# A change to a kernel

A Trainium2 kernel in raw Bass for eight cores. Each change is traced through the code before it is run; then its result is given, and at the end why.

## The inputs

From the reference program:

~~~python
D_MODEL = 1024
BATCH = 16
SEQ = 256
DEPTH = 1
DEC_BATCH = 8
DEC_SEQ = 1024
PAST_LEN = 512
GRID_W = 64
N_DIFF_HEADS = 6
DIFF_HEAD_DIM = 64
DIFF_V_DIM = 2 * DIFF_HEAD_DIM
N_FOURIER_HEADS = 4
FOURIER_HEAD_DIM = 64
D_FOURIER = N_FOURIER_HEADS * FOURIER_HEAD_DIM
D_ATTN = N_DIFF_HEADS * DIFF_V_DIM
D_MIX = D_FOURIER + D_ATTN
D_QK = N_DIFF_HEADS * 2 * DIFF_HEAD_DIM
D_IN = D_FOURIER + 2 * D_QK + D_ATTN
D_FF = 2816
CONV_W = 3
ROPE_THETA = 10000.0
EPS = 1e-6
Q_BLOCK = 128
def setup_inputs(seed: int = 0) -> dict:
    key = jax.random.key(seed)
    ks = jax.random.split(key, 26)
    f32 = jnp.float32
    def nrm(k, shape, s):
        return jax.random.normal(k, shape, f32) * s
    return {
        'x_prompt': nrm(ks[0], (BATCH, SEQ, D_MODEL), 1.0),
        'x_sample': nrm(ks[1], (DEC_BATCH, DEC_SEQ, D_MODEL), 1.0),
        'cache_k': nrm(ks[2], (DEC_BATCH, DEPTH, N_DIFF_HEADS, PAST_LEN, 2, DIFF_HEAD_DIM), 1.0),
        'cache_v': nrm(ks[3], (DEC_BATCH, DEPTH, N_DIFF_HEADS, PAST_LEN, DIFF_V_DIM), 1.0),
        'c': nrm(ks[4], (DEC_BATCH, D_MODEL), 1.0),
        'c_ctx': nrm(ks[5], (D_MODEL,), 1.0),
        'norm1_g': 1.0 + nrm(ks[6], (DEPTH, D_MODEL), 0.02),
        'norm2_g': 1.0 + nrm(ks[7], (DEPTH, D_MODEL), 0.02),
        'w_ada': nrm(ks[8], (DEPTH, D_MODEL, 6 * D_MODEL), 0.5 * D_MODEL ** -0.5),
        'b_ada': nrm(ks[9], (DEPTH, 6 * D_MODEL), 0.02),
        'w_in': nrm(ks[10], (DEPTH, D_MODEL, D_IN), D_MODEL ** -0.5),
        'q_norm_g': 1.0 + nrm(ks[11], (DEPTH, DIFF_HEAD_DIM), 0.02),
        'k_norm_g': 1.0 + nrm(ks[12], (DEPTH, DIFF_HEAD_DIM), 0.02),
        'lam_q1': nrm(ks[13], (DEPTH, DIFF_HEAD_DIM), 0.1),
        'lam_k1': nrm(ks[14], (DEPTH, DIFF_HEAD_DIM), 0.1),
        'lam_q2': nrm(ks[15], (DEPTH, DIFF_HEAD_DIM), 0.1),
        'lam_k2': nrm(ks[16], (DEPTH, DIFF_HEAD_DIM), 0.1),
        'subln_g': 1.0 + nrm(ks[17], (DEPTH, DIFF_V_DIM), 0.02),
        'w_out': nrm(ks[18], (DEPTH, D_MIX, D_MODEL), D_MIX ** -0.5),
        'w_gate': nrm(ks[19], (DEPTH, D_MODEL, D_FF), D_MODEL ** -0.5),
        'w_up': nrm(ks[20], (DEPTH, D_MODEL, D_FF), D_MODEL ** -0.5),
        'conv_w': nrm(ks[21], (DEPTH, CONV_W, D_FF), CONV_W ** -0.5),
        'conv_b': nrm(ks[22], (DEPTH, D_FF), 0.02),
        'w_down': nrm(ks[23], (DEPTH, D_FF, D_MODEL), D_FF ** -0.5),
    }
~~~

## The kernel

This version passes the check below. Parts that the changes do not touch are left out, as marked.

~~~python
import numpy as np
import ml_dtypes
import concourse.bass as bass
import concourse.mybir as mybir
from concourse.bass_utils import run_bass_kernel_spmd
from contextlib import ExitStack
F32 = mybir.dt.float32
BF16 = mybir.dt.bfloat16
AF = mybir.ActivationFunctionType
ALU = mybir.AluOpType
D = 1024
H = 6
DFF = 2816
NFC = DFF // 128
# ... lines 15 to 17 left out
NTOK = 1536
NV = 171
V_BADA, V_N1, V_N2, V_CS, V_CC, V_CW, V_CB, V_QG, V_KG, V_SG = 0, 48, 56, 64, 72, 80, 146, 168, 169, 170
def build_nc():
    nc = bass.Bass("TRN2", target_bir_lowering=False)
    def din(name, shape, dt=F32):
        return nc.dram_tensor(name, list(shape), dt, kind="ExternalInput").ap()
    def dout(name, shape, dt=F32):
        return nc.dram_tensor(name, list(shape), dt, kind="ExternalOutput").ap()
# ... lines 27 to 31 left out
    w_ada = din("w_ada", [24, 128, 8, 256])
# ... lines 33 to 46 left out
    with es:
# ... lines 48 to 51 left out
        ps_all = es.enter_context(nc.psum_tensor("ps_all", [128, 4096], F32))
        def bank(i, n=512, off=0):
            return ps_all[:, i * 512 + off: i * 512 + off + n]
        vec = sb("vec", [128, NV])
        cbf = sb("cbf", [128, 4, 128], BF16)
        blk64, ones_bf, ident, perm = cbf[:, 0, :], cbf[:, 1, :], cbf[:, 2, :], cbf[:, 3, :]
        mods = sb("mods", [128, 6, 8, 2])
        G1 = sb("G1", [128, 8, 2])
        G2 = sb("G2", [128, 8, 2])
        sT = sb("sT", [128, 8, 2], BF16)
        lam_t = sb("lam_t", [128, 8])
        lamb = sb("lamb", [128, 256])
        epsc = sb("epsc", [128, 1])
        tmp16 = sb("tmp16", [128, 3, 16])
        dftc = sb("dftc", [128, 256], BF16)[:]
# ... lines 67 to 73 stand in the diff
            for s_ in shape[1:]:
                n *= s_
            if dt == F32:
                assert off + 4 * n <= ARENA_BYTES
                ap = arena[:, off // 4: off // 4 + n]
            else:
                assert off + 2 * n <= ARENA_BYTES
                ap = arena[:, off // 4: off // 4 + n // 2].bitcast(BF16)
            if len(shape) == 3:
                ap = ap.rearrange("p (a b) -> p a b", a=shape[1])
            elif len(shape) == 4:
                ap = ap.rearrange("p (a b c) -> p a b c", a=shape[1], b=shape[2])
            return ap
        x = [carve(b * 16384, [128, 8, 512]) for b in range(3)]
        hT = carve(49152, [128, 8, NTOK], BF16)
        mixT = hT
        wa0 = [carve(R0 + q * 4096, [128, 8, 256], BF16) for q in range(8)]
# ... lines 91 to 97 stand in the diff
        xfT = carve(R0 + 55584, [128, 2, NTOK], BF16)
        win_slots = [carve(R0 + 61728 + i * 8192, [128, 8, 512], BF16) for i in range(3)]
        sq_r = [carve(R0 + 86304 + i * 1024, [128, 512], BF16) for i in range(2)]
        qnb_r = [carve(R0 + 88352 + i * 1024, [128, 512], BF16) for i in range(2)]
        ln_r = [carve(R0 + 90400 + i * 2048, [128, 512]) for i in range(2)]
        qn_r = [carve(R0 + 94496 + i * 2048, [128, 512]) for i in range(2)]
        t1_r = [carve(R0 + 98592 + i * 2048, [128, 512]) for i in range(2)]
        ropeT = carve(R0 + 102688, [128, 2, 1024])
        cosT, sinT = ropeT[:, 0, :], ropeT[:, 1, :]
        vst_r = [carve(R0 + 113024 + i * 3072, [128, 768]) for i in range(2)]
        kst_r = [carve(R0 + 119168 + i * 2048, [128, 512]) for i in range(2)]
        kT_cache = carve(R0 + 123264, [128, 6, 512], BF16)
        V_cache = carve(R0 + 61728, [128, 4, 6, 130], BF16)
# ... lines 111 to 115 left out
        OS = [carve(oS + i * 4128, [128, 8, 129]) for i in range(2)]
# ... lines 117 to 128 left out
        rs = [carve(oS + i * 128 + 96, [128, 4]) for i in range(2)]
        tsc = [carve(oS + i * 128 + 112, [128, 4]) for i in range(2)]
# ... lines 131 to 142 stand in the diff
        wd = [carve(R0 + o_, [128, NFC, 128], BF16) for o_ in wd_off]
        neglam = lam_t[:, 5:6]
        sgs = lam_t[:, 6:7]
        d_vec, d_cbf, d_lamb = [sem("d_" + n) for n in ("vec", "cbf", "lamb")]
        d_x = [sem("d_x%d" % i) for i in range(3)]
        d_wa0 = [sem("d_wa0_%d" % i) for i in range(8)]
        d_wa1 = [sem("d_wa1_%d" % i) for i in range(4)]
        d_win = [sem("d_win%d" % i) for i in range(3)]
        d_rope, d_dftc, d_dftp, d_dfts, d_vc, d_wout, d_ck = [
            sem("d_" + n) for n in ("rope", "dftc", "dftp", "dfts", "vc", "wout", "ck")]
# ... lines 153 to 160 left out
        ada_mm = sem("ada_mm")
        ada_ev = sem("ada_ev")
        s_G = sem("s_G")
# ... lines 164 to 190 left out
        f2_mm = sem("f2_mm")
# ... lines 192 to 195 left out
        av_mm = sem("av_mm")
# ... lines 197 to 211 left out
        f_ok = sem("f_ok")
        op_mm = sem("op_mm")
        x1_ok = sem("x1_ok")
        sq2_ok = sem("sq2_ok")
        ss2_mm = sem("ss2_mm")
        ln2_ok = sem("ln2_ok")
        rs2_ok = sem("rs2_ok")
        xn2_ok = sem("xn2_ok")
        h2_d = sem("h2_d")
        h2_a = sem("h2_a")
        g_mm = sem("g_mm")
        u_mm = sem("u_mm")
        t1_a = sem("t1_a")
# ... lines 225 to 229 left out
        order = [(m, b) for b in range(3) for m in range(4)] + [(m, b) for m in range(4, 14) for b in range(3)]
        order = [mb for mb in order if mb[0] < 2] + [mb for mb in order if mb[0] >= 2]
# ... lines 232 to 239 stand in the diff
        def rope_no(u):
            return sum(1 for x_ in range(6, u) if order[x_][1] < 2)
# ... lines 242 to 248 left out
        groups = []
        for hh in range(H):
            groups.append(("s", hh, 0))
            groups.append(("p", hh, 1024))
        for hh in range(H):
            groups.append(("s", hh, 512))
        NG = len(groups)
        aun = []
        for gi, (kind, hh, q0) in enumerate(groups):
# ... lines 258 to 260 left out
        NA = len(aun)
        pairs = [(0, 1), (2, 3)]
        av_at = []
        end_step = [0] * NG
        u_next = 0
        while u_next < NA:
            t = len(av_at)
            here = []
            while u_next < NA and u_next <= t - 2 and len(here) < (2 if t - u_next > 2 else 1):
                gi, ti, first, last = aun[u_next]
                if first and gi > 0 and t < end_step[gi - 1] + 2:
                    break
                if last:
                    end_step[gi] = t
                here.append(u_next)
                u_next += 1
# ... lines 277 to 288 stand in the diff
                return kT_own[:, hh, 1024 + 256 * p_ + ti * 128: 1024 + 256 * p_ + (ti + 1) * 128]
            if ti >= 8:
                return kT_cache[:, hh, (ti - 8) * 128:(ti - 7) * 128]
            return kT_own[:, hh, ti * 128:(ti + 1) * 128]
        def v_tile(g, ti, qb):
            kind, hh, q0 = groups[g]
            if kind == "p":
# ... lines 296 to 308 left out
        def pe_program(h):
            def ada_part(j, slots, landed, done, bk):
                for qq in range(4):
                    h.wait_ge(landed[qq], done)
                    for c2 in range(2):
                        c = 2 * qq + c2
                        for k in range(8):
                            ins = h.matmul(bank(bk, 2, 2 * c), slots[qq][:, k, c2 * 128:(c2 + 1) * 128], sT[:, k, :], start=(k == 0), stop=(k == 7))
                    ins.then_inc(ada_mm, 1)
            def sumsq1(b):
                h.wait_ge(sq1_ok, 2 * b + 2)
                for k in range(8):
                    ins = h.matmul(bank(b), ones_bf, sq1[:, k, :], start=(k == 0), stop=(k == 7))
                ins.then_inc(ss1_mm, 1)
# ... lines 323 to 329 left out
            for t in range(NU + 4):
# ... lines 331 to 348 left out
                step = units[t]
                if step[0] == "q":
                    m, b, u = step[1:]
# ... lines 352 to 360 left out
                        h.wait_ge(qn_ok, u - 8)
                    for k in range(8):
# ... lines 363 to 378 stand in the diff
                    h.wait_ge(v_eva, i - 1)
                    h.wait_ge(v_evd, i - 1)
                for k in range(8):
                    h.matmul(bank(B6, 256), hT[:, k, i * 128:(i + 1) * 128], win_slots[0][:, k, 256:512], start=(k == 0), stop=(k == 7))
                for k in range(8):
                    ins = h.matmul(bank(B7), hT[:, k, i * 128:(i + 1) * 128], win_slots[1][:, k, :], start=(k == 0), stop=(k == 7))
                ins.then_inc(v_mm, 1)
# ... lines 386 to 388 left out
            for i in range(12):
# ... lines 390 to 396 left out
                for fc in range(2):
                    ins = h.matmul(bank(i % 4, 256, fc * 256), xfT[:, fc, i * 128:(i + 1) * 128], dftc, start=True, stop=True)
                ins.then_inc(fu_mm, 1)
# ... lines 400 to 402 left out
            for n, (fc, tiles, table, ns, tok0, c0, ncol) in enumerate(f2):
# ... lines 404 to 410 left out
                for jl, j in enumerate(tiles):
                    for cs in range(2):
                        ins = h.matmul(bank(n % 4, ncol), u_tok[:, j, fc * 256 + cs * 128: fc * 256 + cs * 128 + 128],
# ... lines 414 to 423 stand in the diff
            def scores(t):
                g, ti, first, last = aun[t]
                kind, hh, q0 = groups[g]
# ... lines 427 to 429 left out
                halves = [(0, 0, 512)] if kind == "s" else [(0, 0, 256), (1, 256, 256)]
                for p_, c0, n in halves:
                    kt = k_tile(g, ti, p_)
                    q = qT[:, hh, q0 + c0:q0 + c0 + n]
                    h.matmul(bank(pr[0], n, c0), kt[0:64, :], q[0:64, :], start=True, stop=True)
                    ins = h.matmul(bank(pr[1], n, c0), kt[64:128, :], q[64:128, :], start=True, stop=True)
                ins.then_inc(qk_mm, 1)
            def weighted_values(u):
                g, ti, first, last = aun[u]
                E = E_r[u % NE]
                h.wait_ge(e_ok, u + 1)
                for r in range(8):
# ... lines 442 to 444 left out
                    ins = h.matmul(o_region(r), E[:, r // 4, qb * 128:(qb + 1) * 128], v_tile(g, ti, qb),
                                   start=first and r % 3 == 0, stop=last, skip_group_check=True)
                    if last and r in (2, 5):
                        ins.then_inc(o_mm, 1)
                ins.then_inc(av_mm, 1)
# ... lines 450 to 452 left out
            h.wait_ge(f2_eva, 4)
            h.wait_ge(f2_evd, 4)
# ... lines 455 to 496 stand in the diff
                        h.wait_ge(uT_ok, 3 * (f - 2) + b + 2)
                for k in range(8):
# ... lines 499 to 518 stand in the diff
                for b in range(3):
                    up_block(f, b)
            for j in range(24):
# ... lines 522 to 527 left out
                for f in range(NFC):
# ... lines 529 to 532 left out
                    ins = h.matmul(bank(down_bank(j)), wd[d_][:, f, :], uT[:, f, b * 512:(b + 1) * 512], start=(f == 0), stop=(f == NFC - 1))
                ins.then_inc(dn_mm, 1)
        def down_bank(j):
            return (6 * NFC + j) % 8
        def act_program(h):
            cond = vec[:, V_CS:V_CS + 16]
            h.wait_ge(d_vec, 16)
            h.activation(out=tmp16[:, 0, :], in_=cond, func=AF.Exp, scale=-1.0).then_inc(s_cexp, 1)
            h.wait_ge(s_eps, 1)
            def rstd_of(b):
                h.wait_ge(ss1_mm, b + 1)
                h.activation(out=rstd1[b], in_=bank(b), func=AF.Ln, scale=1.0 / D, bias=epsc[:]).then_inc(ln1_ok, 1)
                h.wait_ge(ln1_ok, b + 1)
                h.activation(out=rstd1[b], in_=rstd1[b], func=AF.Exp, scale=-0.5).then_inc(rs1_ok, 1)
            def h_odd(b):
                cnd = 0 if b < 2 else 1
                h.wait_ge(xn_ok, b + 1)
                if b == 0:
                    h.wait_ge(s_G, 1)
                    h.wait_ge(ada_ev, 2)
                for k in range(5, 8):
                    h.activation(out=hT[:, k, b * 512:(b + 1) * 512], in_=xn[b][:, k, :], func=AF.Identity,
                                 scale=G1[:, k, cnd:cnd + 1], bias=mods[:, 0, k, cnd:cnd + 1]).then_inc(h_a, 1)
# ... lines 556 to 566 left out
            for t in range(NU + 4):
                c_ = q_unit(t - 2)
                if c_ and c_[0] >= 2:
# ... lines 570 to 577 left out
                    h.activation(out=ln_r[r], in_=ln_r[r], func=AF.Exp, scale=-0.5).then_inc(rs_ok, 1)
                s_ = q_unit(t - 1)
                if s_:
# ... lines 581 to 584 left out
                    else:
# ... lines 586 to 588 left out
                        h.activation(out=sq_r[u % 2], in_=bank(u % 3), func=AF.Square).then_inc(sq_ok, 1)
# ... lines 590 to 613 left out
                h.activation(out=u_tok[:, i, :], in_=bank(i % 4), func=AF.Copy).then_inc(fu_eva, 1)
            for n, (fc, tiles, table, ns, tok0, c0, ncol) in enumerate(f2):
# ... lines 616 to 621 stand in the diff
                h.wait_ge(qk_mm, t + 1)
                if t >= NE:
                    h.wait_ge(av_mm, t - NE + 1)
                h.activation(out=E.rearrange("p c n -> p (c n)"), in_=ps_all[:, pr[0] * 512: pr[0] * 512 + 1024],
                             func=AF.Exp, scale=0.125).then_inc(e_ok, 1)
                for g in range(NG):
                    if ln_at[g] == t:
                        h.wait_ge(f_vv, g + 1)
# ... lines 630 to 659 stand in the diff
                w1 = vec[:, V_CW + 22 + f:V_CW + 22 + f + 1]
                cb = vec[:, V_CB + f:V_CB + f + 1]
                t1 = t1f[f % 2]
                g0 = ffn_bank(f, 0)
                h.wait_ge(g_mm, 3 * f + 2)
                if f >= 2:
                    h.wait_ge(uT_ok, 3 * (f - 1))
                h.activation(out=t1[:, 0:1024], in_=ps_all[:, g0 * 512:g0 * 512 + 1024], func=AF.Identity, scale=w1, bias=cb).then_inc(t1_a, 1)
                h.wait_ge(g_mm, 3 * f + 3)
                h.activation(out=t1[:, 1024:1536], in_=bank(ffn_bank(f, 2)), func=AF.Identity, scale=w1, bias=cb).then_inc(t1_a, 1)
                h.wait_ge(cv_ok, 4 * f + 4)
                h.activation(out=t1, in_=t1, func=AF.Silu).then_inc(si_ok, 1)
        def dve_program(h):
            cond = vec[:, V_CS:V_CS + 16]
            h.memset(epsc[:], EPS).then_inc(s_eps, 1)
            h.wait_ge(s_cexp, 1)
            h.tensor_scalar(out=tmp16[:, 1, :], in0=tmp16[:, 0, :], scalar1=1.0, scalar2=None, op0=ALU.add).then_inc(s_pre, 1)
# ... lines 677 to 679 left out
            h.tensor_tensor(out=sT[:].rearrange("p k c -> p c k"), in0=cond.rearrange("p (c k) -> p c k", c=2),
                            in1=tmp16[:, 2, :].rearrange("p (c k) -> p c k", c=2), op=ALU.mult).then_inc(s_pre, 1)
# ... lines 682 to 684 left out
            h.tensor_tensor(out=lamjunk[:].rearrange("p (a b) -> p a b", a=2), in0=lv[:, :, 0, :], in1=lv[:, :, 1, :], op=ALU.mult).then_inc(s_pre, 1)
            h.wait_ge(s_pre, 4)
            h.tensor_reduce(out=lam_t[:, 0:2], in_=lamjunk[:].rearrange("p (a b) -> p a b", a=2), axis=mybir.AxisListType.X, op=ALU.add).then_inc(s_pre, 1)
            h.wait_ge(s_cexp, 2)
            h.tensor_tensor(out=lam_t[:, 4:5], in0=lam_t[:, 2:3], in1=lam_t[:, 3:4], op=ALU.subtract).then_inc(s_pre, 1)
            h.wait_ge(s_pre, 6)
            h.tensor_scalar(out=lam_t[:, 5:6], in0=lam_t[:, 4:5], scalar1=LAM_INIT, scalar2=-1.0, op0=ALU.add, op1=ALU.mult).then_inc(s_pre, 1)
# ... lines 692 to 698 stand in the diff
                h.wait_ge(ada_ev, evicted)
                h.scalar_tensor_tensor(out=Gm[:], in0=mods[:, j, :, :], scalar=1.0, in1=vec[:, vcol:vcol + 8].unsqueeze(2).to_broadcast([128, 8, 2]),
                                       op0=ALU.add, op1=ALU.mult).then_inc(s_G, 1)
            def xn_of(b):
                h.wait_ge(rs1_ok, b + 1)
                h.tensor_tensor(out=xn[b], in0=x[b], in1=rstd1[b].unsqueeze(1).to_broadcast([128, 8, 512]), op=ALU.mult).then_inc(xn_ok, 1)
            def h_even(b):
                cnd = 0 if b < 2 else 1
                h.wait_ge(xn_ok, b + 1)
                for k in range(5):
                    h.tensor_scalar(out=hT[:, k, b * 512:(b + 1) * 512], in0=xn[b][:, k, :], scalar1=G1[:, k, cnd:cnd + 1],
                                    scalar2=mods[:, 0, k, cnd:cnd + 1], op0=ALU.mult, op1=ALU.add).then_inc(h_d, 1)
# ... lines 711 to 714 left out
            h.wait_ge(s_G, 1)
            h.wait_ge(ada_ev, 2)
# ... lines 717 to 722 left out
            for t in range(NU + 4):
                d = q_unit(t - 4)
                if d and d[0] >= 2 and d[1] < 2:
# ... lines 726 to 732 left out
                    h.tensor_tensor(out=qn_r[r], in0=bank(5), in1=sinT[:, b * 512:(b + 1) * 512], op=ALU.mult).then_inc(t2_ok, 1)
                    h.wait_ge(t2_ok, w + 1)
                    h.tensor_tensor(out=dst[:, hh, b * 512:(b + 1) * 512], in0=t1_r[r], in1=qn_r[r], op=ALU.add).then_inc(qk_ok, 1)
                c_ = q_unit(t - 2)
                if c_ and c_[0] >= 2:
                    m, b, u = c_
                    r = u % 2
                    gcol = vec[:, V_QG:V_QG + 1] if m < 8 else vec[:, V_KG:V_KG + 1]
                    h.wait_ge(rs_ok, u - 5)
                    if b == 2 and m < 8:
                        h.scalar_tensor_tensor(out=qT[:, m - 2, 1024:1536], in0=bank(u % 3), scalar=gcol, in1=ln_r[r], op0=ALU.mult, op1=ALU.mult).then_inc(qn_ok, 1)
                    elif b == 2:
# ... lines 745 to 747 left out
                        h.scalar_tensor_tensor(out=kst_r[m % 2], in0=bank(u % 3), scalar=gcol, in1=ln_r[r], op0=ALU.mult, op1=ALU.mult).then_inc(qn_ok, 1)
                    else:
                        w = rope_no(u)
                        if rope_before(u) > 0:
                            h.wait_ge(qk_ok, rope_before(u))
# ... lines 753 to 761 stand in the diff
                h.wait_ge(v_mm, i + 1)
                if i < 8:
                    h.tensor_copy(out=V_own[:, i, 2:6, 0:128], in_=bank(B7).rearrange("p (h d) -> p h d", d=128)).then_inc(v_evd, 1)
                else:
# ... lines 766 to 769 left out
                    h.wait_ge(v_evd, i + 1)
# ... lines 771 to 777 stand in the diff
            for n, (fc, tiles, table, ns, tok0, c0, ncol) in enumerate(f2):
# ... lines 779 to 785 stand in the diff
                of = o.rearrange("p r d -> p (r d)")
                h.wait_ge(o_mm, 2 * g + 1)
                h.tensor_copy(out=of[:, 0:387], in_=bank(4, 387)).then_inc(o_ev, 1)
                h.wait_ge(o_mm, 2 * g + 2)
                h.tensor_copy(out=of[:, 387:774], in_=bank(5, 387)).then_inc(o_ev, 1)
                h.wait_ge(av_mm, u_last + 1)
# ... lines 792 to 797 stand in the diff
                h.tensor_tensor(out=rsq[s_], in0=rz[s_][:, 0:4], in1=rz[s_][:, 0:4], op=ALU.mult).then_inc(f_rsq, 1)
                h.wait_ge(f_rho, g + 1)
# ... lines 800 to 805 stand in the diff
                h.tensor_reduce(out=ssq[s_], in_=wsq, axis=mybir.AxisListType.X, op=ALU.add).then_inc(f_ss, 1)
                h.wait_ge(f_ss, g + 1)
                h.wait_ge(f_rsq, g + 1)
                h.tensor_tensor(out=vv[s_], in0=ssq[s_], in1=rsq[s_], op=ALU.mult).then_inc(f_vv, 1)
            def scaled(g):
                s_ = g % 2
                h.wait_ge(f_rs, g + 1)
                h.tensor_tensor(out=tsc[s_], in0=rs[s_], in1=rz[s_][:, 0:4], op=ALU.mult).then_inc(f_t, 1)
                h.wait_ge(f_t, g + 1)
                h.tensor_tensor(out=on_r[s_], in0=w_r[s_], in1=tsc[s_].unsqueeze(2).to_broadcast([128, 4, 128]), op=ALU.mult).then_inc(f_on, 1)
            def to_mix(g):
# ... lines 817 to 852 stand in the diff
                w0 = vec[:, V_CW + f:V_CW + f + 1]
                w2 = vec[:, V_CW + 44 + f:V_CW + 44 + f + 1]
# ... lines 855 to 859 left out
                h.scalar_tensor_tensor(out=t1[:, 1:1024], in0=gs[:, 0:1023], scalar=w0, in1=t1[:, 1:1024], op0=ALU.mult, op1=ALU.add).then_inc(cv_ok, 1)
                h.scalar_tensor_tensor(out=taps(t1, 1, 256), in0=gp[:, :, 0:255], scalar=w0, in1=taps(t1, 1, 256), op0=ALU.mult, op1=ALU.add).then_inc(cv_ok, 1)
                h.wait_ge(cv_ok, 4 * f + 1)
                h.scalar_tensor_tensor(out=t1[:, 0:1023], in0=gs[:, 1:1024], scalar=w2, in1=t1[:, 0:1023], op0=ALU.mult, op1=ALU.add).then_inc(cv_ok, 1)
                h.wait_ge(cv_ok, 4 * f + 2)
                h.scalar_tensor_tensor(out=taps(t1, 0, 255), in0=gp[:, :, 1:256], scalar=w2, in1=taps(t1, 0, 255), op0=ALU.mult, op1=ALU.add).then_inc(cv_ok, 1)
                h.wait_ge(si_ok, f + 1)
                for b in range(3):
                    h.wait_ge(u_mm, 3 * f + b + 1)
                    h.tensor_tensor(out=uT[:, f, b * 512:(b + 1) * 512], in0=t1[:, b * 512:(b + 1) * 512], in1=bank(ffn_bank(f, 3 + b)), op=ALU.mult).then_inc(uT_ok, 1)
            for j in range(24):
                d_, b = j // 3, j % 3
                cnd = 0 if b < 2 else 1
                h.wait_ge(dn_mm, j + 1)
# ... lines 874 to 886 stand in the diff
                h.dma_start(out=win_slots[g % 3], in_=w_in[g]).then_inc(d_win[g % 3], 16)
            for qq in range(4):
                h.dma_start(out=wa0[qq], in_=w_ada[4 + qq]).then_inc(d_wa0[qq], 16)
            for qq in range(4):
                h.dma_start(out=wa0[4 + qq], in_=w_ada[qq]).then_inc(d_wa0[4 + qq], 16)
# ... lines 892 to 915 stand in the diff
                h.dma_start(out=wg_r[f % NGU], in_=w_gate[f]).then_inc(d_gu[f % NGU], 16)
                h.dma_start(out=wu_r[f % NGU], in_=w_up[f]).then_inc(d_gu[f % NGU], 16)
            h.wait_ge(f_ok, NG)
            for f in range(NGU):
                load_gu(f)
            h.wait_ge(op_mm, 24)
# ... lines 922 to 925 left out
            for d_, f in ((2, 17), (3, 19), (4, 20), (5, 21)):
                h.wait_ge(u_mm, 3 * f + 3)
# ... lines 928 to 931 left out
        def sp_program(h):
            h.dma_start(out=vec[:], in_=vecT).then_inc(d_vec, 16)
# ... lines 934 to 973 left out
def _consts():
    bf = ml_dtypes.bfloat16
    blk = np.zeros((128, 128), np.float32)
# ... lines 977 to 1064 left out
~~~

## The check

Each version is built for the chip and then run in the instruction-level simulator with its race detector on. The run must end, and the outputs must be finite and agree with the reference within bounds. A version can fail by a data race, a semaphore race, a deadlock, NaN or inf, wrong values, a read of memory that it has not written, or a refusal by the build. The simulator fills memory that was never written with NaN and refuses most reads of bytes that still belong to an earlier tile.

## Change 1, to the kernel above

~~~diff
--- before.py
+++ after.py
@@ -67,7 +67,7 @@
         dftp = sb("dftp", [128, 2, 512], BF16)[:]
         lamjunk = sb("lamjunk", [128, 128])
         R0 = 73728
-        ARENA_BYTES = R0 + 129408
+        ARENA_BYTES = R0 + 131456
         arena = sb("arena", [128, ARENA_BYTES // 4])
         def carve(off, shape, dt=F32):
             n = 1
@@ -91,7 +91,6 @@
         sq1 = carve(R0 + 53248, [128, 8, 512], BF16)
         xn = [carve(R0 + o_, [128, 8, 512]) for o_ in (36864, 86304, 102688)]
         rstd1 = [carve(R0 + 119072 + b * 2048, [128, 512]) for b in range(3)]
-        wa1 = [carve(R0 + q * 4096, [128, 8, 256], BF16) for q in range(4)]
         V_own = carve(R0, [128, 12, 6, 130], BF16)
         qT = carve(R0 + 18720, [128, 6, NTOK], BF16)
         kT_own = carve(R0 + 37152, [128, 6, NTOK], BF16)
@@ -131,12 +130,16 @@
         oS += 256
         assert oS <= R0 + 104736
         wout = carve(R0 + 104736, [128, 8, D], BF16)
+        wa1 = [carve(R0 + o_, [128, 8, 256], BF16) for o_ in (113024, 117120, 104736, 108832)]
+        sq2e = [carve(R0 + o_, [128, 512], BF16) for o_ in [12480 + k * 1024 for k in range(6)] + [55584, 56608]]
+        rstd2e = [carve(R0 + 57632 + i * 2048, [128, 512]) for i in range(2)]
+        xn2e = [carve(R0 + o_, [128, 512]) for o_ in (121120, 129408)]
         uT = carve(R0, [128, NFC, NTOK], BF16)
         NGU = 6
         wg_r = [carve(R0 + 67584 + i * 4096, [128, 8, 128], BF16) for i in range(NGU)]
         wu_r = [carve(R0 + 67584 + i * 4096 + 2048, [128, 8, 128], BF16) for i in range(NGU)]
         sq2 = [carve(R0 + 92160 + i * 1024, [128, 512], BF16) for i in range(3)]
-        rstd2 = [carve(R0 + 95232 + i * 2048, [128, 512]) for i in range(2)]
+        rstd2 = rstd2e + [carve(R0 + 95232, [128, 512])]
         xn2 = [carve(R0 + 99328 + i * 2048, [128, 512]) for i in range(2)]
         t1f = [carve(R0 + 104448 + i * 6144, [128, NTOK]) for i in range(2)]
         wd_off = [116736, 122368, 67584 + 16896, 67584, 67584 + 5632, 67584 + 11264, 116736, 122368]
@@ -232,8 +235,6 @@
         units = []
         for u, (m, b) in enumerate(order):
             units.append(("q", m, b, u))
-            if (m, b) in ((5, 2), (7, 2), (9, 2), (11, 2)):
-                units.append(("ada", 2 + (m - 5) // 2))
         NU = len(units)
         def q_unit(i):
             return units[i][1:] if 0 <= i < NU and units[i][0] == "q" else None
@@ -277,12 +278,51 @@
             assert u_next >= min(t, NA) - NE + 2
             av_at.append(here)
         NSTEP = len(av_at)
-        LN_AFTER, TR_AFTER = 5, 9
+        LN_AFTER, TR_AFTER = 7, 11
         ln_at = [min(end_step[g] + LN_AFTER, NA - 1) for g in range(NG)]
-        tr_at = [end_step[g] + TR_AFTER for g in range(NG)]
+        tr_step, ada_step, op_step, ss_step = [0] * NG, [0] * 16, [0] * 16, [0] * 2
+        b7_users = []
+        mix_of = {2: [g for g in range(NG) if groups[g][0] == "p"][-1], 0: [g for g in range(NG) if groups[g][2] == 0][-1]}
+        n_tr, n_ada, n_op, t = 0, 0, 0, 0
+        b7_next = 0
+        while n_tr < NG or n_op < 18:
+            if t >= b7_next:
+                blk = 2 if n_op < 9 else 0
+                if n_tr < NG and t >= end_step[n_tr] + TR_AFTER:
+                    tr_step[n_tr] = t
+                    b7_users.append(("tr", n_tr))
+                    n_tr += 1
+                    b7_next = t + 2
+                elif n_ada < 16 and t >= 4 + 5 * n_ada:
+                    ada_step[n_ada] = t
+                    b7_users.append(("ada", n_ada))
+                    n_ada += 1
+                    b7_next = t + 2
+                elif n_op < 18 and n_ada == 16 and n_tr > mix_of[blk] and t >= tr_step[mix_of[blk]] + 2:
+                    if n_op % 9 == 8 and t < op_step[n_op - n_op // 9 - 1] + 5:
+                        t += 1
+                        continue
+                    if n_op % 9 == 8:
+                        ss_step[n_op // 9] = t
+                        b7_users.append(("ss", n_op // 9))
+                    else:
+                        op_step[n_op - n_op // 9] = t
+                        b7_users.append(("op", n_op - n_op // 9))
+                    b7_next = t + (5 if n_op % 9 == 8 else 3)
+                    n_op += 1
+            t += 1
+        b7_before = {b7_users[i]: b7_users[i - 1] for i in range(1, len(b7_users))}
+        ATT_STEPS = max(NSTEP, t + 3)
+        blocks = (2, 0, 1)
         fin_order = sorted([(end_step[g] + 0.5, "ev", g) for g in range(NG)]
+                           + [(end_step[g] + 0.6, "w", g) for g in range(NG)]
+                           + [(end_step[g] + 4.7, "sq", g) for g in range(NG)]
                            + [(end_step[g] + LN_AFTER + 1.5, "on", g) for g in range(NG)]
-                           + [(end_step[g] + TR_AFTER + 0.5, "mix", g) for g in range(NG)])
+                           + [(tr_step[g] + 0.5, "mix", g) for g in range(NG)]
+                           + [(ada_step[n] + 0.5, "ada", n) for n in range(16)]
+                           + [(ada_step[15] + 0.6, "g2", 0)]
+                           + [(op_step[j] + 2.5, "x1", j) for j in range(16)]
+                           + [(ss_step[0] + 5.5 + 1.5 * k, "h2", k) for k in range(8)])
         def k_tile(g, ti, p_):
             kind, hh, q0 = groups[g]
             if kind == "p":
@@ -363,16 +403,10 @@
                         ins = h.matmul(bank(u % 3), win_slots[g % 3][:, k, mc * 128:(mc + 1) * 128], hT[:, k, b * 512:(b + 1) * 512],
                                        start=(k == 0), stop=(k == 7))
                     ins.then_inc(pj_mm, 1)
-                else:
-                    j = step[1]
-                    h.wait_ge(ada_ev, j - 1 if j > 2 else 2)
-                    ada_part(j, wa1, d_wa1, 16 * (j - 1), 6 + j % 2)
             h.wait_ge(d_win[0], 32)
             h.wait_ge(d_win[1], 32)
             for i in range(12):
                 B6, B7 = (6, 7) if i % 2 == 0 else (3, 4)
-                if i == 0:
-                    h.wait_ge(ada_ev, 6)
                 if i == 1:
                     h.wait_ge(ln_ok, 36)
                 if i >= 2:
@@ -414,10 +448,44 @@
                                        table[:, jl, cs * ns + c0: cs * ns + c0 + ncol], start=(idx == 0), stop=(idx == 2 * len(tiles) - 1))
                         idx += 1
                 ins.then_inc(f2_mm, 1)
+            def bank7_free(user):
+                kind, n = b7_before.get(user, ("none", 0))
+                if kind == "tr":
+                    h.wait_ge(f_ok, n + 1)
+                if kind == "ada":
+                    h.wait_ge(ada_ev, 2 + n + 1)
+                if kind == "op":
+                    h.wait_ge(x1_ok, n + 1)
+                if kind == "ss":
+                    h.wait_ge(ln2_ok, n + 1)
+            def ada_quarter(n):
+                bank7_free(("ada", n))
+                h.wait_ge(d_wa1[n % 4], 16 * (n // 4 + 1))
+                for c2 in range(2):
+                    for k in range(8):
+                        ins = h.matmul(bank(7, 2, 2 * c2), wa1[n % 4][:, k, c2 * 128:(c2 + 1) * 128], sT[:, k, :], start=(k == 0), stop=(k == 7))
+                ins.then_inc(ada_mm, 1)
+            def out_proj(j, part):
+                b, m = blocks[j // 8], j % 8
+                if part == 0:
+                    bank7_free(("op", j))
+                    h.wait_ge(f_ok, mix_of[b] + 1)
+                    h.wait_ge(d_wout, 16)
+                for k in ((0, 1, 2), (3, 4, 5), (6, 7))[part]:
+                    ins = h.matmul(bank(7), wout[:, k, m * 128:(m + 1) * 128], mixT[:, k, b * 512:(b + 1) * 512], start=(k == 0), stop=(k == 7))
+                if part == 2:
+                    ins.then_inc(op_mm, 1)
+            def sumsq2_all(i, part):
+                if part == 0:
+                    bank7_free(("ss", i))
+                    h.wait_ge(sq2_ok, 8 * i + 8)
+                for k in ((0, 1, 2), (3, 4, 5), (6, 7))[part]:
+                    ins = h.matmul(bank(7), ones_bf, sq2e[k], start=(k == 0), stop=(k == 7))
+                if part == 2:
+                    ins.then_inc(ss2_mm, 1)
             def transposes(g):
                 h.wait_ge(f_on, g + 1)
-                if g > 0:
-                    h.wait_ge(f_ok, g)
+                bank7_free(("tr", g))
                 for qb in range(4):
                     ins = h.matmul(bank(7, 128, qb * 128), on_r[g % 2][:, qb, :], ident, start=True, stop=True)
                 ins.then_inc(f_tr, 1)
@@ -455,42 +523,42 @@
             h.wait_ge(v_cast, 4)
             h.wait_ge(s_ones, 2)
             h.wait_ge(d_vc, 16)
-            for t in range(max(NSTEP, tr_at[-1] + 1)):
+            for t in range(ATT_STEPS):
                 if t < NA:
                     scores(t)
                 if t < NSTEP:
                     for u in av_at[t]:
                         weighted_values(u)
-                for g in range(NG):
-                    if tr_at[g] == t:
-                        transposes(g)
-            def sumsq2(j):
-                h.wait_ge(sq2_ok, j + 1)
-                if j % 8 == 0 and j >= 16:
-                    h.wait_ge(ln2_ok, j // 8 - 1)
-                h.matmul(bank(4 + (j // 8) % 2), ones_bf, sq2[j % 3], start=(j % 8 == 0), stop=(j % 8 == 7)).then_inc(ss2_mm, 1)
+                if t in tr_step:
+                    transposes(tr_step.index(t))
+                if t in ada_step:
+                    ada_quarter(ada_step.index(t))
+                for part in range(3):
+                    if t - part in op_step:
+                        out_proj(op_step.index(t - part), part)
+                    if t - part in ss_step:
+                        sumsq2_all(ss_step.index(t - part), part)
+            def sumsq2(m):
+                h.wait_ge(sq2_ok, 16 + m + 1)
+                h.matmul(bank(6), ones_bf, sq2[m % 3], start=(m == 0), stop=(m == 7)).then_inc(ss2_mm, 1)
             h.wait_ge(f_ok, NG)
             h.wait_ge(e_ok, NA)
-            h.wait_ge(d_wout, 16)
-            for j in range(24):
-                b, m = j // 8, j % 8
-                if j >= 4:
-                    h.wait_ge(x1_ok, j - 3)
+            h.wait_ge(ln2_ok, 2)
+            for m in range(8):
+                if m >= 3:
+                    h.wait_ge(x1_ok, 16 + m - 2)
                 for k in range(8):
-                    ins = h.matmul(bank(j % 4), wout[:, k, m * 128:(m + 1) * 128], mixT[:, k, b * 512:(b + 1) * 512],
+                    ins = h.matmul(bank((1, 4, 7)[m % 3]), wout[:, k, m * 128:(m + 1) * 128], mixT[:, k, 512:1024],
                                    start=(k == 0), stop=(k == 7))
                 ins.then_inc(op_mm, 1)
-                if j >= 2:
-                    sumsq2(j - 2)
-            sumsq2(22)
-            sumsq2(23)
+                if m >= 2:
+                    sumsq2(m - 2)
             def gate_block(f, b):
                 h.wait_ge(d_gu[f % NGU], 32 * (f // NGU + 1))
                 if f == 0:
-                    h.wait_ge(h2_d, 4 * b + 4)
-                    h.wait_ge(h2_a, 4 * b + 4)
-                    h.wait_ge(x1_ok, 24)
-                    h.wait_ge(ln2_ok, 3 if b == 2 else 1)
+                    h.wait_ge(h2_d, (12, 16, 8)[b])
+                    if b < 2:
+                        h.wait_ge(h2_a, 4 * b + 4)
                 else:
                     h.wait_ge(cv_ok, 4 * f)
                     if b < 2 and f >= 2:
@@ -499,20 +567,20 @@
                     ins = h.matmul(bank(ffn_bank(f, b)), wg_r[f % NGU][:, k, :], hT[:, k, b * 512:(b + 1) * 512], start=(k == 0), stop=(k == 7))
                 ins.then_inc(g_mm, 1)
             def up_block(f, b):
-                if f == 0:
-                    h.wait_ge(ln2_ok, 2 if b < 2 else 3)
-                elif b == 2:
+                if f > 0 and b == 2:
                     h.wait_ge(uT_ok, 3 * (f - 1) + 1)
                 for k in range(8):
                     ins = h.matmul(bank(ffn_bank(f, 3 + b)), wu_r[f % NGU][:, k, :], hT[:, k, b * 512:(b + 1) * 512], start=(k == 0), stop=(k == 7))
                 ins.then_inc(u_mm, 1)
+            gate_block(0, 2)
+            sumsq2(6)
+            up_block(0, 2)
+            sumsq2(7)
             gate_block(0, 0)
+            up_block(0, 0)
+            h.wait_ge(x1_ok, 24)
             gate_block(0, 1)
-            h.wait_ge(ln2_ok, 3)
-            up_block(0, 0)
             up_block(0, 1)
-            gate_block(0, 2)
-            up_block(0, 2)
             for f in range(1, NFC):
                 for b in range(3):
                     gate_block(f, b)
@@ -616,6 +684,11 @@
                 if n % 2 == 1:
                     h.wait_ge(f2_mm, n + 1)
                     h.activation(out=mixT[:, fc, tok0 + c0: tok0 + c0 + ncol], in_=bank(n % 4, ncol), func=AF.Copy).then_inc(f2_eva, 1)
+            def rstd_of_block(i):
+                h.wait_ge(ss2_mm, (1, 2, 10)[i])
+                h.activation(out=rstd2[i], in_=bank((7, 7, 6)[i]), func=AF.Ln, scale=1.0 / D, bias=epsc[:]).then_inc(ln2_ok, 1)
+                h.wait_ge(ln2_ok, i + 1)
+                h.activation(out=rstd2[i], in_=rstd2[i], func=AF.Exp, scale=-0.5).then_inc(rs2_ok, 1)
             for t in range(NA):
                 E = E_r[t % NE]
                 pr = pairs[t % 2]
@@ -630,30 +703,22 @@
                         h.activation(out=rs[g % 2], in_=vv[g % 2], func=AF.Ln, scale=1.0 / 128, bias=epsc[:]).then_inc(f_ln, 1)
                         h.wait_ge(f_ln, g + 1)
                         h.activation(out=rs[g % 2], in_=rs[g % 2], func=AF.Exp, scale=-0.5).then_inc(f_rs, 1)
-            def norm2(b):
-                cnd = 0 if b < 2 else 1
-                h.wait_ge(ss2_mm, 8 * b + 8)
-                if b == 2:
-                    h.wait_ge(xn2_ok, 8)
-                h.activation(out=rstd2[b % 2], in_=bank(4 + b % 2), func=AF.Ln, scale=1.0 / D, bias=epsc[:]).then_inc(ln2_ok, 1)
-                h.wait_ge(ln2_ok, b + 1)
-                h.activation(out=rstd2[b % 2], in_=rstd2[b % 2], func=AF.Exp, scale=-0.5).then_inc(rs2_ok, 1)
-            def h2_odd(b, k):
-                cnd = 0 if b < 2 else 1
-                h.wait_ge(xn2_ok, 8 * b + k + 1)
+                if t == ss_step[0] + 2:
+                    rstd_of_block(0)
+            def h2_odd(i, k):
+                b = blocks[i]
+                h.wait_ge(xn2_ok, 8 * i + k + 1)
                 h.activation(out=hT[:, k, b * 512:(b + 1) * 512], in_=xn2[k % 2], func=AF.Identity,
-                             scale=G2[:, k, cnd:cnd + 1], bias=mods[:, 3, k, cnd:cnd + 1]).then_inc(h2_a, 1)
-            for j in range(24):
-                b, m = j // 8, j % 8
-                h.wait_ge(x1_ok, j + 1)
-                if j >= 3:
-                    h.wait_ge(ss2_mm, j - 2)
-                h.activation(out=sq2[j % 3], in_=x[b][:, m, :], func=AF.Square).then_inc(sq2_ok, 1)
-                if b > 0 and m == 2:
-                    norm2(b - 1)
-                if b > 0 and m >= 4:
-                    h2_odd(b - 1, 2 * (m - 4) + 1)
-            norm2(2)
+                             scale=G2[:, k, 0:1], bias=mods[:, 3, k, 0:1]).then_inc(h2_a, 1)
+            rstd_of_block(1)
+            for m in range(8):
+                h.wait_ge(x1_ok, 16 + m + 1)
+                if m >= 3:
+                    h.wait_ge(ss2_mm, 2 + m - 2)
+                h.activation(out=sq2[m % 3], in_=x[1][:, m, :], func=AF.Square).then_inc(sq2_ok, 1)
+                if m % 2 == 1:
+                    h2_odd(1, m)
+            rstd_of_block(2)
             for k in range(1, 8, 2):
                 h2_odd(2, k)
             for f in range(NFC):
@@ -692,7 +757,7 @@
             h.tensor_scalar(out=lam_t[:, 6:7], in0=vec[:, V_SG:V_SG + 1], scalar1=1.0 - LAM_INIT, scalar2=None, op0=ALU.mult).then_inc(s_pre, 1)
             def ada_mods(g, j):
                 h.wait_ge(ada_mm, 4 * g + 4)
-                bk = (6, 7)[g] if g < 2 else 6 + j % 2
+                bk = 6 + g
                 h.tensor_tensor(out=mods[:, j, :, :], in0=bank(bk, 16).rearrange("p (c t) -> p c t", t=2),
                                 in1=vec[:, V_BADA + j * 8:V_BADA + j * 8 + 8].unsqueeze(2).to_broadcast([128, 8, 2]), op=ALU.add).then_inc(ada_ev, 1)
             def scale_of(Gm, j, vcol, evicted):
@@ -753,9 +818,6 @@
                         h.scalar_tensor_tensor(out=qn_r[r], in0=bank(u % 3), scalar=gcol, in1=ln_r[r], op0=ALU.mult, op1=ALU.mult).then_inc(qn_ok, 1)
                         h.wait_ge(qn_ok, u - 5)
                         h.tensor_tensor(out=t1_r[r], in0=qn_r[r], in1=cosT[:, b * 512:(b + 1) * 512], op=ALU.mult).then_inc(t1_ok, 1)
-                if t < NU and units[t][0] == "ada":
-                    ada_mods(units[t][1], units[t][1])
-            h.wait_ge(ada_ev, 6)
             h.memset(V_own[:, :, :, 128:129], 1.0).then_inc(s_ones, 1)
             for i in range(12):
                 B7 = 7 if i % 2 == 0 else 4
@@ -771,7 +833,6 @@
                     h.wait_ge(v_eva, i + 1)
                     h.tensor_copy(out=V_own[:, i, :, 0:128], in_=vst.rearrange("p (h d) -> p h d", d=128)).then_inc(v_cast, 1)
             h.memset(V_cache[:, :, :, 128:129], 1.0).then_inc(s_ones, 1)
-            scale_of(G2, 4, V_N2, 6)
             for i in range(1, 12, 2):
                 h.wait_ge(fu_mm, i + 1)
                 h.tensor_copy(out=u_tok[:, i, :], in_=bank(i % 4)).then_inc(fu_evd, 1)
@@ -779,7 +840,7 @@
                 if n % 2 == 0:
                     h.wait_ge(f2_mm, n + 1)
                     h.tensor_copy(out=mixT[:, fc, tok0 + c0: tok0 + c0 + ncol], in_=bank(n % 4, ncol)).then_inc(f2_evd, 1)
-            def evict_and_norm(g):
+            def evict(g):
                 s_ = g % 2
                 u_last = max(u for u in range(NA) if aun[u][0] == g)
                 o = OS[s_]
@@ -792,6 +853,9 @@
                 h.tensor_copy(out=of[:, 774:1032], in_=bank(6, 258)).then_inc(o_ev, 1)
                 h.wait_ge(o_ev, 3 * g + 3)
                 h.reciprocal(out=rz[s_].unsqueeze(2), in_=o[:, :, 128:129]).then_inc(f_rz, 1)
+            def combine(g):
+                s_ = g % 2
+                o = OS[s_]
                 h.wait_ge(f_rz, g + 1)
                 h.scalar_tensor_tensor(out=rho[s_].unsqueeze(2), in0=o[:, 0:4, 128:129], scalar=neglam, in1=rz[s_][:, 4:8].unsqueeze(2),
                                        op0=ALU.mult, op1=ALU.mult).then_inc(f_rho, 1)
@@ -800,6 +864,8 @@
                 for qb in range(4):
                     h.scalar_tensor_tensor(out=w_r[s_][:, qb, :], in0=o[:, 4 + qb, 0:128], scalar=rho[s_][:, qb:qb + 1], in1=o[:, qb, 0:128],
                                            op0=ALU.mult, op1=ALU.add).then_inc(f_w, 1)
+            def sum_of_squares(g):
+                s_ = g % 2
                 h.wait_ge(f_w, 4 * g + 4)
                 h.tensor_tensor(out=wsq, in0=w_r[s_], in1=w_r[s_], op=ALU.mult).then_inc(f_sq, 1)
                 h.wait_ge(f_sq, g + 1)
@@ -817,36 +883,56 @@
                 kind, hh, q0 = groups[g]
                 h.wait_ge(f_tr, g + 1)
                 h.tensor_scalar(out=mixT[:, 2 + hh, q0:q0 + 512], in0=bank(7), scalar1=sgs, scalar2=None, op0=ALU.mult).then_inc(f_ok, 1)
+            def ada_quarter_mods(n):
+                j, c0 = 2 + n // 4, 2 * (n % 4)
+                h.wait_ge(ada_mm, 8 + n + 1)
+                h.tensor_tensor(out=mods[:, j, c0:c0 + 2, :], in0=bank(7, 4).rearrange("p (c t) -> p c t", t=2),
+                                in1=vec[:, V_BADA + j * 8 + c0:V_BADA + j * 8 + c0 + 2].unsqueeze(2).to_broadcast([128, 2, 2]), op=ALU.add).then_inc(ada_ev, 1)
+            def residual(j, src_):
+                b, m = blocks[j // 8], j % 8
+                cnd = 0 if b < 2 else 1
+                h.wait_ge(op_mm, j + 1)
+                if j == 0:
+                    h.wait_ge(s_G, 2)
+                h.scalar_tensor_tensor(out=x[b][:, m, :], in0=src_, scalar=mods[:, 2, m, cnd:cnd + 1], in1=x[b][:, m, :],
+                                       op0=ALU.mult, op1=ALU.add).then_inc(x1_ok, 1)
+            def norm2_chunk(i, k):
+                b = blocks[i]
+                cnd = 0 if b < 2 else 1
+                n = 8 * i + k
+                ring = xn2e if i == 0 else xn2
+                h.wait_ge(rs2_ok, i + 1)
+                if i > 0 and k % 2 == 1 and n >= 10:
+                    h.wait_ge(h2_a, (n - 8) // 2)
+                if (i == 0 and k >= 2) or (i > 0 and k % 2 == 0 and n >= 10):
+                    h.wait_ge(h2_d, k - 1 if i == 0 else 8 + (n - 8) // 2)
+                h.tensor_tensor(out=ring[k % 2], in0=x[b][:, k, :], in1=rstd2[i], op=ALU.mult).then_inc(xn2_ok, 1)
+                if i == 0 or k % 2 == 0:
+                    h.wait_ge(xn2_ok, n + 1)
+                    h.tensor_scalar(out=hT[:, k, b * 512:(b + 1) * 512], in0=ring[k % 2], scalar1=G2[:, k, cnd:cnd + 1],
+                                    scalar2=mods[:, 3, k, cnd:cnd + 1], op0=ALU.mult, op1=ALU.add).then_inc(h2_d, 1)
             for key, what, g in fin_order:
                 if what == "ev":
-                    evict_and_norm(g)
+                    evict(g)
+                elif what == "w":
+                    combine(g)
+                elif what == "sq":
+                    sum_of_squares(g)
                 elif what == "on":
                     scaled(g)
+                elif what == "mix":
+                    to_mix(g)
+                elif what == "ada":
+                    ada_quarter_mods(g)
+                elif what == "g2":
+                    scale_of(G2, 4, V_N2, 18)
+                elif what == "x1":
+                    residual(g, bank(7))
                 else:
-                    to_mix(g)
-            def norm2_chunk(b, k):
-                cnd = 0 if b < 2 else 1
-                n = 8 * b + k
-                h.wait_ge(rs2_ok, b + 1)
-                if n >= 2 and k % 2 == 1:
-                    h.wait_ge(h2_a, n // 2)
-                if n >= 2 and k % 2 == 0:
-                    h.wait_ge(h2_d, n // 2)
-                h.tensor_tensor(out=xn2[k % 2], in0=x[b][:, k, :], in1=rstd2[b % 2], op=ALU.mult).then_inc(xn2_ok, 1)
-                if k % 2 == 0:
-                    h.wait_ge(xn2_ok, n + 1)
-                    h.tensor_scalar(out=hT[:, k, b * 512:(b + 1) * 512], in0=xn2[0], scalar1=G2[:, k, cnd:cnd + 1],
-                                    scalar2=mods[:, 3, k, cnd:cnd + 1], op0=ALU.mult, op1=ALU.add).then_inc(h2_d, 1)
-            h.wait_ge(s_G, 2)
-            for j in range(24):
-                b, m = j // 8, j % 8
-                cnd = 0 if b < 2 else 1
-                h.wait_ge(op_mm, j + 1)
-                h.scalar_tensor_tensor(out=x[b][:, m, :], in0=bank(j % 4), scalar=mods[:, 2, m, cnd:cnd + 1], in1=x[b][:, m, :],
-                                       op0=ALU.mult, op1=ALU.add).then_inc(x1_ok, 1)
-                if b > 0 and m >= 4:
-                    norm2_chunk(b - 1, 2 * (m - 4))
-                    norm2_chunk(b - 1, 2 * (m - 4) + 1)
+                    norm2_chunk(0, g)
+            for m in range(8):
+                residual(16 + m, bank((1, 4, 7)[m % 3]))
+                norm2_chunk(1, m)
             for k in range(8):
                 norm2_chunk(2, k)
             for f in range(NFC):
@@ -874,13 +960,10 @@
                 h.scalar_tensor_tensor(out=x[b][:, d_, :], in0=bank(down_bank(j)), scalar=mods[:, 5, d_, cnd:cnd + 1], in1=x[b][:, d_, :],
                                        op0=ALU.mult, op1=ALU.add).then_inc(y_ok, 1)
         def pool_program(h):
-            def load_wa1(j):
-                for qq in range(4):
-                    if j == 2:
-                        h.wait_ge(ada_mm, qq + 1)
-                    else:
-                        h.wait_ge(ada_mm, 4 * j - 4 + qq + 1)
-                    h.dma_start(out=wa1[qq], in_=w_ada[4 * j + qq]).then_inc(d_wa1[qq], 16)
+            def load_wa1(n):
+                if n >= 4:
+                    h.wait_ge(ada_mm, 8 + n - 3)
+                h.dma_start(out=wa1[n % 4], in_=w_ada[8 + n]).then_inc(d_wa1[n % 4], 16)
             def load_win(g):
                 if g >= 3:
                     h.wait_ge(pj_mm, last_unit(g - 3) + 1)
@@ -892,24 +975,33 @@
             load_win(0)
             load_win(1)
             load_win(2)
-            load_wa1(2)
             load_win(3)
-            load_wa1(3)
             load_win(4)
-            load_wa1(4)
-            load_wa1(5)
             h.wait_ge(h_d, 15)
             h.dma_start(out=kT_cache, in_=ck).then_inc(d_ck, 16)
             h.wait_ge(v_mm, 12)
             h.dma_start(out=V_cache[:, :, :, 0:128], in_=cv.rearrange("p a (h d) -> p a h d", d=128)).then_inc(d_vc, 16)
-            h.wait_ge(f2_mm, 8)
             h.wait_ge(d_nv[0], 32)
             h.wait_ge(d_nv[1], 32)
             h.wait_ge(v_cast, 4)
             h.wait_ge(d_nk[0], 48)
             h.wait_ge(d_nk[1], 48)
             h.wait_ge(kc_ok, 6)
+            load_wa1(0)
+            load_wa1(1)
+            h.wait_ge(f2_mm, 8)
+            for n in range(2, 16):
+                load_wa1(n)
+            h.wait_ge(ada_mm, 24)
             h.dma_start(out=wout, in_=w_out).then_inc(d_wout, 16)
+            u_p = max(u for u in range(NA) if groups[aun[u][0]][0] == "p")
+            h.wait_ge(av_mm, u_p + 1)
+            for j in range(16):
+                h.wait_ge(x1_ok, j + 1)
+                if j == 8:
+                    h.wait_ge(ss2_mm, 1)
+                xb = x[blocks[j // 8]][:, j % 8, :]
+                h.tensor_tensor(out=sq2e[j % 8], in0=xb, in1=xb, op=ALU.mult).then_inc(sq2_ok, 1)
             def load_gu(f):
                 if f >= NGU:
                     h.wait_ge(u_mm, 3 * (f - NGU) + 3)
~~~

### Trace

1. The hunks in order.
 - Arena grows by 2048 bytes.
 - `wa1` moves to 113024, 117120, 104736, 108832. New carves are `sq2e`, `rstd2e`, `xn2e`; `rstd2` gets three entries.
 - "ada" units leave the projection schedule.
 - A step scheduler shares bank 7 among "tr", "ada", "op" and "ss".
 - PE: the ada steps and the wait `ada_ev, 6` go; `bank7_free`, `ada_quarter`, `out_proj`, `sumsq2_all` come. Only block 1's output projection stays behind attention, on banks 1, 4, 7 with sums in 6. The f=0 gate and up order changes.
 - ACT: `rstd_of_block`, a new `h2_odd`, and squares for block 1 only.
 - DVE: finishing is split, with quarter modulations, `residual` and a new `norm2_chunk`.
 - Pool: `load_wa1` by quarter, and squares for 16 chunks.

2. Space. Arena is 73728 + 131456 = 205184 bytes. The other printed tensors are 684 + 1024 + 384 + 64 + 64 + 32 + 32 + 1024 + 4 + 192 + 512 + 2048 + 512 = 6576. The sum is 211760. The Trainium skill's SBUF page gives about 208 KiB usable, so about 1,200 bytes remain. `xn2e[1]` ends at 129408 + 2048 = 131456, exactly the arena's end. Lines 48 to 51 are left out, so a small tensor there stays unknown. No failure is shown.

3. Are the new carves free when written? `sq2e[0..5]` covers 12480 to 18624. A `V_own` tile is 6·130·2 = 1560 bytes, so this is tiles 8 to 11, the prompt values. Pool waits `av_mm, u_p + 1`, the last prompt unit, before writing. `sq2e[6..7]` and `rstd2e` lie in `xfT` (55584 to 61728), last read by the `fu_mm` matmuls; Pool has passed `f2_mm, 8`. `wa1[0]` and `wa1[1]` cover 113024 to 121216, over `vst_r` and `kst_r[0]`; the waits on `d_nv`, `v_cast`, `d_nk` and `kc_ok` stand before them. `wa1[2..3]` wait also for `f2_mm, 8`. `wout` waits `ada_mm, 24`, all quarters. Carves in lines 111 to 128 are left out, so overlap with those cannot be settled. Printed ones close.

4. Quarter counts. `ada_mm` stands at 8 after the first two parts. Quarter n makes it 9 + n, and `ada_quarter_mods` waits `8 + n + 1`. Slot reuse at n = 4 waits 9, quarter 0; at n = 15 it waits 20, quarter 11. `d_wa1[n % 4]` reaches 16, 32, 48, 64, as waited. `ada_ev` ends at 2 + 16 = 18, which `scale_of(G2, 4, V_N2, 18)` needs. `j = 2 + n // 4` runs 2 to 5. Closed.

5. Does `rstd_of_block(0)` ever run, given `if t == ss_step[0] + 2` inside `range(NA)`? A sample group has 12 key tiles and a prompt group 2, if the left-out loop does as `k_tile` suggests: NA = 12·12 + 6·2 = 156. Group 11 ends near step 86 and is transposed near 97. Block 2's projections then start near 99, three steps apart with a transpose or two between, the eighth near 124. `ss_step[0]` is near 129, so step 131 is under 156. `op_step[n_op - n_op // 9 - 1]` gives index 7 at n_op = 8 and 15 at n_op = 17, the last projections. Closed.

6. Can the new bank 7 users deadlock? PE issues part 2 at op step + 2, DVE's "x1" is keyed at + 2.5, and the next user comes at + 3, waiting `x1_ok`. "ss" starts at least five steps after its last projection; Pool's squares need `x1_ok`, behind the wait on `av_mm`, and at j = 8 also `ss2_mm, 1`. ACT computes block 0 of the list at ss + 2, after that step's exponent, and "h2" is keyed at ss + 5.5. Each of these waits points to work keyed earlier. Every predecessor kind in `bank7_free` is mapped to its reader: `f_ok`, `ada_ev`, `x1_ok`, `ln2_ok`. Closed.

7. `sq2_ok` has two incrementers, Pool (16) and ACT (8). Can ACT's first come early? ACT runs `rstd_of_block(1)` first, which waits `ss2_mm, 2`, and that matmul group waited `sq2_ok, 16`. Ordered. `h2_d` reaches 8 after block 2, 12 after block 0, 16 after block 1, matching `(12, 16, 8)[b]`; `h2_a` reaches 4 then 8, matching `4 * b + 4`. Closed. Pool's new `tensor_tensor` touches SBUF only, which is legal.

8. f=0 order against the `g_mm` readers. The new PE order is `gate_block(0, 2)`, `sumsq2(6)`, `up_block(0, 2)`, `sumsq2(7)`, `gate_block(0, 0)`, `up_block(0, 0)`, wait `x1_ok, 24`, `gate_block(0, 1)`, `up_block(0, 1)`. So `g_mm` is 1 after b=2, 2 after b=0, 3 after b=1. ACT is unchanged: `h.wait_ge(g_mm, 3 * f + 2)`, which is 2 at f=0, then it reads `ps_all[:, g0 * 512:g0 * 512 + 1024]`, the banks of gate blocks 0 and 1. Before, the order 0, 1, 2 made the value 2 mean just these two. Now the value 2 means blocks 2 and 0, and block 1 is not covered.

9. Does another wait order it? Gate block 1 needs `h2_a, 8`, which ACT's own `h2_odd(2, 7)` supplies as its last instruction before the f loop. ACT's read at f=0 therefore follows the very increment that lets `gate_block(0, 1)` start, and its only further waits are `g_mm, 2`, met by `gate_block(0, 0)`, which needs only `h2_d, 12` and `h2_a, 4`. `if f >= 2` skips the other wait. Nothing makes ACT wait for the eight matmuls of block 1. The exact text of `ffn_bank` is left out, but the 1024-column read over blocks 0 and 1 implies adjacent banks, and `down_bank` and the new waits agree with `(6f + i) % 8`, so bank 1. ACT reads bank 1 while TensorE writes it, and the Trainium skill's PSUM page states that such a pair on one bank and quadrant is a collision that hardware does not arbitrate. The suspicion holds.

10. The same shift touches `u_mm`: values 1, 2, 3 now mean blocks 2, 0, 1, while DVE waits `3 * f + b + 1`. For b=0 the value 1 is block 2, though the earlier `si_ok, 1` follows `g_mm, 3`, and `up_block(0, 0)` precedes gate block 1 on PE. For b=1, `u_mm >= 2` does not cover `up_block(0, 1)`, issued after gate block 1: a second unordered read. Later f run 0, 1, 2 in order and count correctly.

11. Weighing: carves, quarter counts and the bank 7 schedule close as far as printed. The read in step 9 is unordered on every schedule, with the increment that releases the writer issued just before the reader. It would also pick up stale finite projections, but the race detector meets the unordered pair first. The unordered `u_mm` read comes after it. The forecast is a data race on the gate bank at f=0.

Verdict before the run: it fails with a data race (chance of passing: 4 in 100).

### Result

The version failed with a data race.

~~~text
PsumBankConflict: PSUM bank conflict (core 0): PE WRITE(ps_all) and the earlier Activation READ(ps_all) both use PSUM bank 1, partitions 0-31, and nothing orders them: the earlier instruction is Activation instruction #404 and engine PE is only synchronized with Activation instructions through #403.
Prior Instruction I-6929 : ACT Activation out=[dt.float32@arena_set+44544:[[51296, 128], [1, 1024]]] in=[dt.float32@ps_all_set:[[4096, 128], [1, 1024]], dt.float32@vec_set+146:[[171, 128], [1, 1]], dt.float32@vec_set+102:[[171, 128], [1, 1]], 0] func=ActivationFunctionType.Identity  update:S[t1_a]++1
Current Instruction I-4091 :  PE Matmult out=[dt.float32@ps_all_set+512:[[4096, 128], [1, 512]]] in=[dt.bfloat16@arena_set+25088:[[102592, 128], [1, 512]], dt.bfloat16@arena_set+70656:[[102592, 128], [1, 128]]] start_tensor_calc=True stop_tensor_calc=False tile_size=(128, 128) tile_position=(0, 0) 
~~~

## Trying a fix

Step 9 found this. PE's WRITE on bank 1 is `gate_block(0, 1)`; Activation #404 is the 1024-column Identity read let through by `g_mm` 2. PE is synchronized only through #403, likely `h2_odd(2, 7)`. Step 10's `u_mm` slip is mended as well.

~~~diff
--- before.py
+++ after.py
@@ -727,5 +727,5 @@
                 t1 = t1f[f % 2]
                 g0 = ffn_bank(f, 0)
-                h.wait_ge(g_mm, 3 * f + 2)
+                h.wait_ge(g_mm, 3 * f + 2 if f > 0 else 3)
                 if f >= 2:
                     h.wait_ge(uT_ok, 3 * (f - 1))
@@ -952,5 +952,5 @@
                 h.wait_ge(si_ok, f + 1)
                 for b in range(3):
-                    h.wait_ge(u_mm, 3 * f + b + 1)
+                    h.wait_ge(u_mm, 3 * f + b + 1 if f > 0 else (2, 3, 1)[b])
                     h.tensor_tensor(out=uT[:, f, b * 512:(b + 1) * 512], in0=t1[:, b * 512:(b + 1) * 512], in1=bank(ffn_bank(f, 3 + b)), op=ALU.mult).then_inc(uT_ok, 1)
             for j in range(24):
~~~

At f=0 the third `g_mm` increment is block 1's, so ACT reads banks 0 and 1 after both writers; `u_mm` 2, 3, 1 name blocks 0, 1, 2. PE's six f=0 blocks wait for neither ACT's convolution pass nor `uT_ok`, so no cycle arises. Totals and space stay unchanged. The remaining risk is a later fault that the stop hid, in the reuse of arena bytes by left-out loads or carves; the printed bank waits for f=1 and f=2 close. Chance of passing: 86 in 100.

The patched version passed the check.

The passing run confirms that the patched counts leave no conflict the detector reports, though the patched version was not run on a chip. The patch cures the fault: 3 on `g_mm` covers both blocks that ACT reads, and `(2, 3, 1)[b]` on `u_mm` matches the new order, with no more order than the reads need. It keeps the whole change. The `u_mm` hunk was not run alone, so its need rests on the code.

## Why change 1 failed

The rule: a semaphore count vouches only for work issued up to the increment that reaches it, which the code shows. That two engines on one bank and quadrant collide is from the Trainium skill's PSUM page. Before the change PE issued the gate blocks 0, 1, 2, so a count of 2 covered exactly the two that ACT reads. On a chip bank 1 might also be read before its projection is there.

The trace in hindsight. Steps 8 and 9 decided it, naming the wait, the bank and the releasing increment; the message agrees with them, though it does not say which line its #403 is. Step 9's "needs only" leaves out `gate_block(0, 0)`'s wait on `d_gu[0]` and its place behind `sumsq2(7)` on PE; neither orders ACT's read after block 1. Step 5 rested on the left-out unit loop, step 9 partly on the left-out `ffn_bank`; the message settles bank 1. The second fault, step 10's `u_mm` count, never showed in a run, since the check stopped at the first; the patched version mends both. Its pass also settles, for the simulator, the open doubts of steps 2 and 3 on space and left-out carves.

To carry over. When the issue order of blocks that increment one semaphore changes, recheck every wait on an intermediate count, in the other engines' unchanged code too, for which blocks it now vouches.
